# A change to a kernel

A Trainium2 kernel in Tile. Each change is traced through the code before it is run; then its result is given, and at the end why.

## The inputs

From the reference program:

~~~python
D_MODEL = 1024
BATCH = 1
SEQ = 1024
DEPTH = 1
N_MEM = 256
D_MIX = D_MODEL
ML_HEADS = 4
ML_DH = D_MIX // 2 // ML_HEADS
ML_W = ML_HEADS * ML_DH
ML_CHUNK = 64
CONV_W = 4
FX_HEADS = 8
FX_DH = (D_MIX - ML_W) // FX_HEADS
FX_W = FX_HEADS * FX_DH
Q_BLOCK = 128
X_HEADS = 4
X_DH = D_MODEL // X_HEADS
D_FF = 4 * D_MODEL
EPS = 1e-6
IN_SIZES = (2 * ML_W, ML_W, ML_W, ML_HEADS, ML_HEADS, FX_W, FX_W, FX_W, FX_HEADS)
IN_COLS = 4 * ML_W + 2 * ML_HEADS + 3 * FX_W + FX_HEADS
kernel_name = "hymba_mlstm_fox_hybrid"
_drawn_inputs = setup_inputs
def setup_inputs(seed: int = 0) -> dict:
    key = jax.random.key(seed)
    ks = jax.random.split(key, 24)
    f32 = jnp.float32
    def w(k, shape, fan_in):
        return jax.random.normal(k, shape, f32) * (fan_in ** -0.5)
    def gain(k, shape):
        return 1.0 + 0.1 * jax.random.normal(k, shape, f32)
    def small(k, shape):
        return 0.01 * jax.random.normal(k, shape, f32)
    return {
        "x": jax.random.normal(ks[0], (BATCH, SEQ, D_MODEL), f32),
        "mem": jax.random.normal(ks[1], (BATCH, N_MEM, D_MODEL), f32),
        "ln1": gain(ks[2], (DEPTH, D_MODEL)),
        "w_in": w(ks[3], (DEPTH, D_MODEL, IN_COLS), D_MODEL),
        "ml_conv_w": w(ks[4], (DEPTH, CONV_W, 2 * ML_W), CONV_W),
        "ml_conv_b": small(ks[5], (DEPTH, 2 * ML_W)),
        "ml_b_i": small(ks[6], (DEPTH, ML_HEADS)),
        "ml_b_f": 3.0 + 0.1 * jax.random.normal(ks[7], (DEPTH, ML_HEADS), f32),
        "ml_norm": gain(ks[8], (DEPTH, ML_W)),
        "fx_b_f": 3.0 + 0.1 * jax.random.normal(ks[9], (DEPTH, FX_HEADS), f32),
        "w_out": w(ks[10], (DEPTH, D_MIX, D_MODEL), D_MIX),
        "ln_x": gain(ks[11], (DEPTH, D_MODEL)),
        "ln_mem": gain(ks[12], (DEPTH, D_MODEL)),
        "w_xq": w(ks[13], (DEPTH, D_MODEL, D_MODEL), D_MODEL),
        "w_xkv": w(ks[14], (DEPTH, D_MODEL, 2 * D_MODEL), D_MODEL),
        "w_xo": w(ks[15], (DEPTH, D_MODEL, D_MODEL), D_MODEL),
        "ln2": gain(ks[16], (DEPTH, D_MODEL)),
        "w_ff1": w(ks[17], (DEPTH, D_MODEL, D_FF), D_MODEL),
        "w_ff2": w(ks[18], (DEPTH, D_FF, D_MODEL), D_FF),
        "ln_f": gain(ks[19], (D_MODEL,)),
    }
def setup_inputs(seed=0):
    import zlib
    import numpy as np
    out = dict(_drawn_inputs(seed))
    spreads = {}
    factors = {'ml_conv_b': 8.0,
     'ml_b_i': 64.0,
     'ml_b_f': 30.192,
     'fx_b_f': 31.696,
     'ln_x': 5.23,
     'ln_mem': 3.704}
    for name, (base, spread) in spreads.items():
        noise = np.random.default_rng([zlib.crc32(name.encode()), seed]).standard_normal(out[name].shape)
        drawn = base * np.exp(spread * noise) if base else spread * noise
        out[name] = __import__('jax').numpy.asarray(drawn.astype(out[name].dtype))
    for name, factor in factors.items():
        out[name] = (out[name] * factor).astype(out[name].dtype)
    return out
~~~

## The kernel

This version passes the check below.

~~~python
from contextlib import ExitStack
import numpy as np
import concourse.bass as bass
import concourse.tile as tile
from concourse import mybir
from concourse._compat import with_exitstack
F32 = mybir.dt.float32
F32R = mybir.dt.float32r
AF = mybir.ActivationFunctionType
ALU = mybir.AluOpType
PSUM = bass.MemoryType.PSUM
DRAM = bass.MemoryType.DRAM
P = 128
T = 1024
TH = 512
D = 1024
KT = D // P
NM = 256
MLH = 4
FXH = 8
FXD = 64
XH = 4
DFF = 4096
KX = 1
CA, CB = {0: (2, 2), 1: (1, 2), 2: (1, 4)}[KX]
EPS = 1e-6
BIG = 1e30
def log1p_poly(degree=11):
    n = 400
    t = np.cos(np.pi * (np.arange(n) + 0.5) / n)
    x = (t + 1) / 2
    c = np.polynomial.chebyshev.Chebyshev.fit(x, np.log1p(x) / x, degree - 1, domain=[0, 1])
    return [float(v) for v in c.convert(kind=np.polynomial.Polynomial).coef[::-1]]
@with_exitstack
def hybrid_layer(ctx: ExitStack, tc: tile.TileContext, a: dict, out: bass.AP):
    nc = tc.nc
    v, s, g = nc.vector, nc.scalar, nc.gpsimd
    pool = ctx.enter_context(tc.tile_pool(name="sb", bufs=1))
    psum = ctx.enter_context(tc.tile_pool(name="ps", bufs=1, space=PSUM))
    dram = ctx.enter_context(tc.tile_pool(name="dr", bufs=1, space=DRAM))
    count = [0]
    def name(tag):
        count[0] += 1
        return f"{tag}_{count[0]}"
    def sb(tag, shape, bufs, dt=F32):
        return pool.tile(shape, dt, tag=tag, name=name(tag), bufs=bufs)
    def act(dt=F32R):
        return sb("act", [P, 8, TH], 6, dt)
    BUFS = dict(a=1, b=2, c=2, d=2, e=2, f=2, p=2, y=1)
    def w4(shape=(P, 1024), dt=F32):
        t = sb("w4", [P, 1024], 9, dt)[: shape[0]]
        return t.rearrange("p (a b) -> p a b", b=shape[2]) if len(shape) == 3 else t
    def z4():
        return sb("z4", [P, T + 3], 2)
    def w2(tag, n=512, dt=F32, p=P):
        return sb("r_" + tag, [P, 512], BUFS[tag], dt)[:p, :n]
    def col(tag, n=1, bufs=3):
        return sb("c_" + tag, [P, 8], bufs)[:, :n]
    def ps_tile(tag, bufs, width=512):
        return psum.tile([P, width], F32, tag=tag, name=name(tag), bufs=bufs)
    def sc():
        return ps_tile("sc", 2, 1024)
    def tp():
        return ps_tile("tp", 2)
    def ov_():
        return ps_tile("ov", 1)
    turn = [0]
    banks = ["tp", "mm", "tp"]
    def mm():
        tag = banks[turn[0] % len(banks)]
        turn[0] += 1
        return ps_tile(tag, 1 if tag == "mm" else 2)
    def const(n, shape, dt=F32):
        return pool.tile(shape, dt, tag=n, name=n, bufs=1)
    load = nc.sync.dma_start
    ones = const("ones", [P, 1])
    g.memset(ones, 1.0)
    ident = const("ident", [P, P])
    g.memset(ident, 1.0)
    g.affine_select(out=ident, in_=ident, pattern=[[-1, P]], compare_op=ALU.is_equal, fill=0.0, base=0, channel_multiplier=1)
    BF16 = mybir.dt.bfloat16
    identb = const("identb", [P, P], BF16)
    v.tensor_copy(identb, ident)
    causal = const("causal", [P, P], BF16)
    g.memset(causal, 0.0)
    g.affine_select(out=causal, in_=causal, pattern=[[-1, P]], compare_op=ALU.is_ge, fill=-BIG, base=0, channel_multiplier=1)
    half = const("half", [P, 8])
    g.memset(half, -0.5)
    vec = const("vec", [P, a["vec"].shape[1]])
    def split(hi, lo, src, scale=None):
        if scale is None:
            s.activation(hi, src, AF.Copy)
            v.tensor_tensor(out=lo, in0=src, in1=hi.bitcast(F32), op=ALU.subtract)
        else:
            s.activation(hi, src, AF.Copy, scale=scale)
            v.scalar_tensor_tensor(out=lo, in0=src, scalar=scale, in1=hi.bitcast(F32), op0=ALU.mult, op1=ALU.subtract)
    aid = [v]
    spare = {}
    def rotate(*tags):
        spare[tags] = spare.get(tags, -1) + 1
        return w2(tags[spare[tags] % len(tags)])
    def weights(src, n=1024):
        return weight_parts(weight_load(src, n))
    def weight_load(src, n=1024):
        raw = sb("wr", [P, 1024], 2)[:, :n]
        load(raw, src)
        return raw
    def weight_parts(raw):
        n = raw.shape[1]
        hi = sb("wh", [P, 1024], 3, F32R)[:, :n]
        lo = sb("wl", [P, 1024], 3, F32R)[:, :n]
        parts = 2 if aid[0] is g else 1
        for i in range(parts):
            c = slice(i * n // parts, (i + 1) * n // parts)
            s.activation(hi[:, c], raw[:, c], AF.Copy)
        for i in range(parts):
            c = slice(i * n // parts, (i + 1) * n // parts)
            aid[0].tensor_tensor(out=lo[:, c], in0=raw[:, c], in1=hi[:, c].bitcast(F32), op=ALU.subtract)
        return hi, lo
    def mm3(ps, w, x, first, last):
        nc.tensor.matmul(ps, w[1], x[0], start=first, stop=False)
        nc.tensor.matmul(ps, w[0], x[1], start=False, stop=False)
        nc.tensor.matmul(ps, w[0], x[0], start=False, stop=last)
    def both(pair, f):
        return f(pair[0]), f(pair[1])
    def rsqrt_cols(out_, sums, scale, n):
        var = col("var", n)
        v.tensor_scalar(out=var, in0=sums, scalar1=scale, scalar2=EPS, op0=ALU.mult, op1=ALU.add)
        y = col("y", n)
        g.tensor_tensor(out=y, in0=var, in1=half[:, :n], op=ALU.pow)
        t = col("t", n)
        v.tensor_tensor(out=t, in0=y, in1=y, op=ALU.mult)
        v.tensor_tensor(out=t, in0=t, in1=var, op=ALU.mult)
        v.tensor_scalar(out=t, in0=t, scalar1=-0.5, scalar2=1.5, op0=ALU.mult, op1=ALU.add)
        v.tensor_tensor(out=out_, in0=y, in1=t, op=ALU.mult)
    def spread(ps, cols, n):
        for t in range(n):
            nc.tensor.matmul(ps[:, t * P : (t + 1) * P], cols[:, t : t + 1].broadcast_to([P, P]), ident, start=True, stop=True)
    def sum_cols(ps, src, n):
        for t in range(n):
            nc.tensor.matmul(ps[:, t : t + 1], src[:, t * P : (t + 1) * P], ones, start=True, stop=True)
    def square_sum(acc, x, first, by=s, add=v):
        sq = acc if first else w2("c")[:, : x.shape[-1]]
        if by is s:
            s.activation(sq, x, AF.Square)
        else:
            by.tensor_tensor(out=sq, in0=x, in1=x, op=ALU.mult)
        if not first:
            add.tensor_tensor(out=acc, in0=sq, in1=acc, op=ALU.add)
    def rsqrt_row(acc, r, nt, parts=1):
        ps = ov_()
        for t in range(nt):
            for e in range(parts):
                at = (e * nt + t) * P
                nc.tensor.matmul(ps[:, t : t + 1], acc[:, at : at + P], ones, start=e == 0, stop=e == parts - 1)
        rsqrt_cols(r, ps[:, :nt], 1.0 / D, nt)
        rb = ov_()
        spread(rb, r, nt)
        return rb[:, : nt * P]
    def norm_spread(x):
        acc = w2("b")
        for k in range(KT):
            square_sum(acc, x[:, k], k == 0)
        return rsqrt_row(acc, col("r", 4), 4)
    def norm_split(x, gain, hi, lo):
        rb = norm_spread(x)
        for k in range(KT):
            h = w2("f")
            v.scalar_tensor_tensor(out=h, in0=x[:, k], scalar=vec[:, gain + k : gain + k + 1], in1=rb, op0=ALU.mult, op1=ALU.mult)
            split(hi[:, k], lo[:, k], h)
    row = const("row", [P, T])
    rcol = const("rcol", [P, 8])
    def proj(w, x, tiles, kn=KT, order=None, into=None):
        wv = both(w, lambda t: t.rearrange("p (k c) -> p k c", k=kn))
        for half, n in order or [(hf, n) for n in range(tiles) for hf in range(2)]:
            ps = mm() if into is None else into
            for k in range(kn):
                mm3(ps, both(wv, lambda t: t[:, k, n * P : (n + 1) * P]), both(x[half], lambda t: t[:, k]), k == 0, k == kn - 1)
            yield n, half, ps
    VEC = {}
    at = 0
    for n_, w_ in (("ln1", 8), ("ln_x", 8), ("ln_mem", 8), ("ln2", 8), ("ln_f", 8), ("conv_w", 32), ("conv_b", 8), ("ml_norm", 4), ("b_i", 1), ("b_f", 1)):
        VEC[n_] = at
        at += w_
    load(vec, a["vec"])
    kxd = dram.tile([XH, P, 2, 2, NM], F32, name="kxd")
    vxd = dram.tile([XH, P, 2, 2, NM], F32, name="vxd")
    hmd = dram.tile([P, 2, KT, NM], F32, name="hmd")
    row_m = const("row_m", [P, NM])
    rcol_m = const("rcol_m", [P, 2])
    def mem_prepare():
        acc = w2("b")
        for i in range(KT // 2):
            raw = w2("f")
            load(raw.rearrange("p (k c) -> p k c", k=2), a["mem"][:, 2 * i : 2 * i + 2])
            square_sum(acc, raw, i == 0)
            hi = w2("p", dt=F32R)
            for e in range(2):
                c = slice(e * NM, e * NM + NM)
                gain = vec[:, VEC["ln_mem"] + 2 * i + e :][:, 0:1]
                split(hi[:, c], raw[:, c].bitcast(F32R), raw[:, c], gain)
            for p_, t in enumerate((hi.bitcast(F32), raw)):
                load(hmd[:, p_, 2 * i : 2 * i + 2], t.rearrange("p (k c) -> p k c", k=2))
        s.activation(row_m, rsqrt_row(acc, rcol_m, 2, 2), AF.Copy)
    def mem_keys(hm, n):
        w = both(weights(a["w_xk"][n]), lambda t: t.rearrange("p (k c) -> p k c", k=KT))
        ps = mm()
        for k in range(KT):
            mm3(ps[:, :NM], both(w, lambda t: t[:, k]), (hm[:, 0, k], hm[:, 1, k]), k == 0, k == KT - 1)
        lo = w2("p", NM)
        with tc.high_priority():
            v.tensor_tensor(out=lo, in0=ps[:, :NM], in1=row_m, op=ALU.mult)
        hi = w2("p", NM, F32R)
        split(hi, lo.bitcast(F32R), lo)
        load(kxd[n // 2, :, 0, n % 2], hi.bitcast(F32))
        load(kxd[n // 2, :, 1, n % 2], lo)
    def mem_values(hm, hd):
        ws = [both(weights(a["w_xv"][hd, i]), lambda t: t.rearrange("p (k c) -> p k c", k=4)) for i in range(2)]
        for t in range(2):
            ps = mm()[:, :NM]
            for k in range(KT):
                x = (hm[:, 0, k, t * P : (t + 1) * P], hm[:, 1, k, t * P : (t + 1) * P])
                mm3(ps, x, both(ws[k // 4], lambda z: z[:, k % 4]), k == 0, k == KT - 1)
            o = w2("p", dt=F32R).rearrange("p (e c) -> p e c", e=2)
            with tc.high_priority():
                split(o[:, 0], o[:, 1], ps, rcol_m[:, t : t + 1])
            load(vxd[hd, :, :, t], o.bitcast(F32))
    xa = act(F32)
    xb = [w4((P, 2, TH)) for _ in range(4)]
    xs = [[xa[:, k] for k in range(KT)], [xb[k // 2][:, k % 2] for k in range(KT)]]
    h = [(act(), act()), (act(), act())]
    mv = (act(), act())
    def mv_sink(t, c, ps):
        split(mv[0][:, t, c * 256 : c * 256 + 256], mv[1][:, t, c * 256 : c * 256 + 256], ps, rcol[:, t : t + 1])
    def load_x(hf, i):
        for k in range(4 * i, 4 * i + 4):
            load(xs[hf][k], a["x"][:, k, hf * TH : hf * TH + TH])
    raws = []
    for i in range(2):
        raws.append(weight_load(a["w_mv"][0, i]))
        load_x(0, i)
    for i in range(2):
        load_x(1, i)
    wg_raw = z4()[:, : KT * 16].rearrange("p (k c) -> p k c", k=KT)
    load(wg_raw, a["w_gate"])
    accs = []
    ws = []
    tiles = []
    def cut_x(hf, i, by):
        for k in range(4 * i, 4 * i + 4):
            split(h[hf][0][:, k], h[hf][1][:, k], xs[hf][k], vec[:, VEC["ln1"] + k :][:, 0:1])
            if by is not None:
                square_sum(accs[hf], xs[hf][k], k == 0, by)
    def first_values(hf, i):
        for t in range(4):
            for k in range(4 * i, 4 * i + 4):
                x = both(h[hf], lambda z: z[:, k, t * P : (t + 1) * P])
                mm3(tiles[hf][t], x, both(ws[i], lambda z: z[:, k % 4]), k == 0, k == KT - 1)
    def factors(hf):
        s.activation(row[:, hf * TH : hf * TH + TH], rsqrt_row(accs[hf], rcol[:, 4 * hf : 4 * hf + 4], 4), AF.Copy)
    for hf in range(2):
        wide = sc()
        tiles.append([wide[:, 0:256], wide[:, 512:768], mm()[:, 0:256], mm()[:, 0:256]])
        accs.append(w2("b"))
    for i in range(2):
        cut_x(0, i, g)
        ws.append(both(weight_parts(raws[i]), lambda t: t.rearrange("p (k c) -> p k c", k=4)))
        first_values(0, i)
    factors(0)
    for i in range(2):
        cut_x(1, i, None)
    for t in range(4):
        mv_sink(t, 0, tiles[0][t])
    for i in range(2):
        first_values(1, i)
    for k in range(KT):
        square_sum(accs[1], xs[1][k], k == 0)
    factors(1)
    for t in range(4, 8):
        mv_sink(t, 0, tiles[1][t - 4])
    GW = 12
    wg = w4((P, KT, P), F32R)
    g.memset(wg.bitcast(F32), 0.0)
    for src, dst in ((slice(0, 4), 0), (slice(4, 16), 64)):
        n_ = src.stop - src.start
        split(wg[:, :, dst : dst + n_], wg[:, :, dst + 32 : dst + 32 + n_], wg_raw[:, :, src])
    lf = w4((GW, T))
    ii = w4((GW, T))
    for hf in range(2):
        ps = mm()
        for k in range(KT):
            for p_ in (1, 0):
                nc.tensor.matmul(ps, wg[:, k], h[hf][p_][:, k], start=k == 0 and p_ == 1, stop=k == KT - 1 and p_ == 0)
        sl = slice(hf * TH, hf * TH + TH)
        for dst, q, b in ((ii, 0, "b_i"), (lf, 64, "b_f")):
            t = w2("c", p=GW)
            s.activation(t, ps[q + 32 : q + 32 + GW], AF.Copy)
            v.tensor_tensor(out=t, in0=ps[q : q + GW], in1=t, op=ALU.add)
            v.tensor_tensor(out=t, in0=t, in1=row[:GW, sl], op=ALU.mult)
            v.tensor_scalar(out=dst[:, sl], in0=t, scalar1=vec[0:GW, VEC[b] : VEC[b] + 1], scalar2=None, op0=ALU.add)
    e = w4((GW, T))
    s.activation(e, lf, AF.Abs)
    s.activation(e, e, AF.Exp, scale=-1.0)
    poly = log1p_poly()
    q = w4((GW, T))
    v.tensor_scalar(out=q, in0=e, scalar1=poly[0], scalar2=poly[1], op0=ALU.mult, op1=ALU.add)
    v.tensor_tensor(out=q, in0=q, in1=e, op=ALU.mult)
    for c in poly[2:]:
        v.scalar_tensor_tensor(out=q, in0=q, scalar=c, in1=e, op0=ALU.add, op1=ALU.mult)
    v.scalar_tensor_tensor(out=lf, in0=lf, scalar=0.0, in1=q, op0=ALU.min, op1=ALU.subtract)
    on = w4((GW, T))
    g.memset(on, 1.0)
    cum = e
    v.tensor_tensor_scan(out=cum, data0=on, data1=lf, initial=0.0, op0=ALU.mult, op1=ALU.add)
    rel = q
    v.tensor_tensor(out=rel, in0=ii, in1=cum, op=ALU.subtract)
    run = ii
    v.tensor_tensor_scan(out=run[0:MLH], data0=rel[0:MLH], data1=rel[0:MLH], initial=0.0, op0=ALU.max, op1=ALU.max)
    top = lf
    v.tensor_tensor(out=top[0:MLH], in0=cum[0:MLH], in1=run[0:MLH], op=ALU.add)
    neg = on
    v.tensor_scalar(out=neg[0:MLH], in0=run[0:MLH], scalar1=-1.0, scalar2=None, op0=ALU.mult)
    rows = dram.tile([MLH, T], F32, name="rows")
    load(rows, neg[0:MLH])
    gcol = const("gcol", [P, 8, MLH])
    emc = const("emc", [P, 8, MLH])
    for dst, src in ((gcol, rel), (emc, top)):
        tps = ov_()
        for j in range(8):
            nc.tensor.transpose(tps[:, j * MLH : (j + 1) * MLH], src[0:MLH, j * P : (j + 1) * P], ident[:MLH, :MLH])
        s.activation(dst.rearrange("p a b -> p (a b)"), tps[:, : 8 * MLH], AF.Copy if dst is gcol else AF.Exp, scale=1.0 if dst is gcol else -1.0)
    decay = dram.tile([2, 2, GW, T], F32, name="decay")
    cut = (w4(dt=F32R)[:GW], w4(dt=F32R)[:GW])
    for sign in range(2):
        split(cut[0], cut[1], cum, 1.0 - 2.0 * sign)
        for p_ in range(2):
            load(decay[sign, p_], cut[p_].bitcast(F32))
    def token_major(w_src, sink, cs=(0, 1)):
        for c in cs:
            ws = [both(weights(w_src[c, i]), lambda t: t.rearrange("p (k c) -> p k c", k=4)) for i in range(2)]
            for t in range(8):
                hf, tt = divmod(t, 4)
                ps = mm()[:, 0:256]
                for k in range(KT):
                    x = both(h[hf], lambda z: z[:, k, tt * P : (tt + 1) * P])
                    mm3(ps, x, both(ws[k // 4], lambda z: z[:, k % 4]), k == 0, k == KT - 1)
                sink(t, c, ps)
    def conv_silu(n, hi, lo):
        w = weights(a["w_in"][n])
        z = z4()
        g.memset(z[:, 0:3], 0.0)
        for _, hf, ps in proj(w, h, 1):
            v.tensor_tensor(out=z[:, 3 + hf * TH : 3 + hf * TH + TH], in0=ps, in1=row[:, hf * TH : hf * TH + TH], op=ALU.mult)
        y = z4()[:, :T]
        cw = VEC["conv_w"] + 4 * n
        v.tensor_scalar(out=y, in0=z[:, 0:T], scalar1=vec[:, cw : cw + 1], scalar2=vec[:, VEC["conv_b"] + n : VEC["conv_b"] + n + 1], op0=ALU.mult, op1=ALU.add)
        for j in range(1, 4):
            v.scalar_tensor_tensor(out=y, in0=z[:, j : j + T], scalar=vec[:, cw + j : cw + j + 1], in1=y, op0=ALU.mult, op1=ALU.add)
        t = z[:, 0:T]
        s.activation(t, y, AF.Tanh, scale=0.5)
        v.scalar_tensor_tensor(out=y, in0=t, scalar=1.0, in1=y, op0=ALU.add, op1=ALU.mult)
        split(hi, lo, y, 0.5)
    mix = dram.tile([2, 2, P, KT, TH], F32, name="mix")
    def ml_head(hd, q, k, og):
        fac = col("fac", 8)
        nums = []
        dens = col("dens", 8)
        sqs = col("sqs", 8)
        for hf in range(2):
            nmb = w2("a")
            load(nmb, rows[hd : hd + 1, hf * TH : hf * TH + TH].broadcast_to([P, TH]))
            num = ov_()
            acc = w2("b")
            last = 4 * hf + 3
            for j in range(last + 1):
                d0 = max(0, j - 4 * hf)
                c0 = min(d0 * P, 256)
                if j % 2 == 0:
                    spp = sc()
                sp = spp[:, j % 2 * 512 : j % 2 * 512 + 512]
                ks = both(k, lambda z: z[:, j * P : (j + 1) * P])
                mm3(sp[:, c0:], ks, both(q, lambda z: z[:, hf * TH + c0 : hf * TH + TH]), True, True)
                wt = acc if j == 0 else w2("c")
                s.activation(wt[:, c0:], nmb[:, c0:], AF.Exp, bias=gcol[:, j, hd : hd + 1])
                if j >= 4 * hf:
                    n_ = d0 * P + P - c0
                    g.affine_select(out=wt[:, c0 : c0 + n_], in_=wt[:, c0 : c0 + n_], pattern=[[1, n_]], compare_op=ALU.is_ge, fill=0.0, base=c0 - d0 * P, channel_multiplier=-1)
                v.scalar_tensor_tensor(out=wt[:, c0:], in0=sp[:, c0:], scalar=float(P) ** -0.5, in1=wt[:, c0:], op0=ALU.mult, op1=ALU.mult)
                wh, wl = w2("d", dt=F32R), w2("e", dt=F32R)
                split(wh[:, c0:], wl[:, c0:], wt[:, c0:])
                if j:
                    g.tensor_tensor(out=acc[:, c0:], in0=wt[:, c0:], in1=acc[:, c0:], op=ALU.add)
                mm3(num[:, c0:], both(mv, lambda z: z[:, j, hd * P : (hd + 1) * P]), (wh[:, c0:], wl[:, c0:]), j == 0, j == last)
            nsb = w2("f")
            s.activation(nsb, num, AF.Copy)
            sq = w2("c")
            s.activation(sq, num, AF.Square)
            ps = sc()
            sum_cols(ps[:, 0:4], acc, 4)
            sum_cols(ps[:, 4:8], sq, 4)
            s.activation(dens[:, 4 * hf : 4 * hf + 4], ps[:, 0:4], AF.Abs)
            v.tensor_copy(sqs[:, 4 * hf : 4 * hf + 4], ps[:, 4:8])
            nums.append(nsb)
        v.tensor_tensor(out=dens, in0=dens, in1=emc[:, :, hd], op=ALU.max)
        rd = col("rd", 8)
        v.reciprocal(rd, dens)
        v.tensor_tensor(out=sqs, in0=sqs, in1=rd, op=ALU.mult)
        v.tensor_tensor(out=sqs, in0=sqs, in1=rd, op=ALU.mult)
        rsqrt_cols(fac, sqs, 1.0 / P, 8)
        v.tensor_tensor(out=fac, in0=fac, in1=rd, op=ALU.mult)
        for hf in range(2):
            fb = sc()[:, :TH]
            spread(fb, fac[:, 4 * hf : 4 * hf + 4], 4)
            y = nums[hf]
            v.scalar_tensor_tensor(out=y, in0=y, scalar=vec[:, VEC["ml_norm"] + hd : VEC["ml_norm"] + hd + 1], in1=fb, op0=ALU.mult, op1=ALU.mult)
            v.scalar_tensor_tensor(out=y, in0=og[:, hf * TH : hf * TH + TH], scalar=1.0, in1=y, op0=ALU.add, op1=ALU.mult)
            yh, yl = w2("y", dt=F32R), y.bitcast(F32R)
            split(yh, yl, y, 0.5)
            load(mix[hf, 0, :, hd], yh.bitcast(F32))
            load(mix[hf, 1, :, hd], yl.bitcast(F32))
    fqk = dram.tile([2, 2, 4, P, T], F32, name="fqk")
    def fx_project(which, n):
        w = weights(a["w_in"][12 + 4 * which + n])
        for _, hf, ps in proj(w, h, 1):
            lo = w2("p")
            v.scalar_tensor_tensor(out=lo, in0=ps, scalar=1.0 if which else FXD ** -0.5, in1=row[:, hf * TH : hf * TH + TH], op0=ALU.mult, op1=ALU.mult)
            hi = w2("p", dt=F32R)
            split(hi, lo.bitcast(F32R), lo)
            load(fqk[which, 0, n, :, hf * TH : hf * TH + TH], hi.bitcast(F32))
            load(fqk[which, 1, n, :, hf * TH : hf * TH + TH], lo)
    fv = []
    def fv_sink(t, c, ps):
        if c == 0:
            fv.append(w4((P, FXH, P), F32R))
        o = fv[t][:, 4 * c : 4 * c + 4]
        split(o[:, :, 0:FXD], o[:, :, FXD:], ps.rearrange("p (h c) -> p h c", h=4), rcol[:, t : t + 1])
    def ml_project(hd):
        q = (w4(dt=F32R), w4(dt=F32R))
        k = (w4(dt=F32R), w4(dt=F32R))
        conv_silu(hd, *q)
        conv_silu(MLH + hd, *k)
        og = w4()
        for _, hf, ps in proj(weights(a["w_in"][8 + hd]), h, 1):
            o = og[:, hf * TH : hf * TH + TH]
            v.tensor_tensor(out=o, in0=ps, in1=row[:, hf * TH : hf * TH + TH], op=ALU.mult)
            s.activation(o, o, AF.Tanh, scale=0.5)
        return q, k, og
    token_major(a["w_mv"], mv_sink, (1,))
    mem_prepare()
    ready = ml_project(0)
    for hd in range(MLH):
        ml_head(hd, *ready)
        if hd < MLH - 1:
            ready = ml_project(hd + 1)
        fx_project(0, hd)
        fx_project(1, hd)
    token_major(a["w_fv"], fv_sink)
    stacks = []
    for _ in range(2):
        t = act().rearrange("p a b -> p (a b)").rearrange("p (i c) -> p i c", i=4)
        g.memset(t[0:FXD, 2:4].bitcast(F32), 0.0)
        g.memset(t[32:34, 2].bitcast(F32), 1.0)
        g.memset(t[0:2, 3].bitcast(F32), 1.0)
        stacks.append(t)
    def fx_load(hd):
        n, e = divmod(hd, 2)
        hs = stacks[hd % 2]
        rng = slice(e * FXD, e * FXD + FXD)
        lo_, up = slice(0, FXD), slice(FXD, P)
        for rows_, i, which, part in ((lo_, 0, 0, 0), (up, 0, 0, 1), (lo_, 1, 1, 0), (up, 1, 1, 0), (up, 2, 0, 0), (up, 3, 1, 1)):
            load(hs[rows_, i].bitcast(F32), fqk[which, part, n, rng, :])
        for at_, i, sign in ((0, 2, 0), (32, 3, 1)):
            load(hs[at_ : at_ + 2, i].bitcast(F32), decay[sign, :, MLH + hd, :])
    def fx_scores(hd, hf):
        qs, kh, qs2, kl = (stacks[hd % 2][:, i] for i in range(4))
        pt = act(F32).rearrange("p a b -> p (a b)").rearrange("p (i c) -> p i c", i=4)
        for d in range(4):
            i = 4 * hf + d
            wid = (i + 1) * P
            it = slice(i * P, (i + 1) * P)
            mx, den, rden = col("mx"), col("den"), col("rden")
            sp = sc()
            for c0 in range(0, wid, 512):
                c1 = min(c0 + 512, wid)
                c2 = max(c1, c0 + 256)
                nc.tensor.matmul(sp[:, c0:c2], qs2[:, it], kl[:, c0:c2], start=True, stop=False)
                nc.tensor.matmul(sp[:, c0:c2], qs[:, it], kh[:, c0:c2], start=False, stop=c1 < wid)
            nc.tensor.matmul(sp[:, wid - P : wid], identb, causal, start=False, stop=True)
            v.tensor_reduce(out=mx, in_=sp[:, :wid], axis=mybir.AxisListType.X, op=ALU.max, negate=True)
            s.activation(pt[:, d, :wid], sp[:, :wid], AF.Exp, bias=mx, accum_out=den)
            v.reciprocal(rden, den)
            g.tensor_scalar(out=pt[:, d, :wid], in0=pt[:, d, :wid], scalar1=rden, scalar2=1.0, op0=ALU.mult, op1=ALU.mult)
        return pt
    def fx_values(hd, hf, pt, om):
        rng = slice(hd % 2 * FXD, hd % 2 * FXD + FXD)
        last = 4 * hf + 3
        ov = ov_()
        for j in range(last + 1):
            d0 = max(0, j - 4 * hf)
            c0 = min(d0 * P, 256)
            ps = tp()
            for d in range(d0, 4):
                nc.tensor.transpose(ps[:, d * P : (d + 1) * P], pt[:, d, j * P : (j + 1) * P], ident)
            ph, pl = w2("d", dt=F32R), w2("e", dt=F32R)
            if d0 == 3:
                g.memset(ph[:, 256:384].bitcast(F32), 0.0)
                g.memset(pl[:, 256:384].bitcast(F32), 0.0)
            split(ph[:, d0 * P :], pl[:, d0 * P :], ps[:, d0 * P :])
            vt = fv[j][:, hd]
            nc.tensor.matmul(ov[:, c0:], vt, pl[:, c0:], start=j == 0, stop=False)
            nc.tensor.matmul(ov[:, c0:], vt, ph[:, c0:], start=False, stop=j == last)
        t = w2("c")
        s.activation(t[0:FXD], ov[FXD:], AF.Copy)
        v.tensor_tensor(out=om[hf][rng], in0=ov[0:FXD], in1=t[0:FXD], op=ALU.add)
    x1d = dram.tile([2, P, KT, TH], F32, name="x1d")
    def mix_load(k0, k1, hf):
        t = act().rearrange("p (e k) c -> p e k c", e=2)
        for p_ in range(2):
            load(t[:, p_, : k1 - k0].bitcast(F32), mix[hf, p_, :, k0:k1])
        return [(t[:, 0, k], t[:, 1, k]) for k in range(k1 - k0)]
    def mix_tile(k, hf):
        t = z4()[:, :T].bitcast(F32R).rearrange("p (e c) -> p e c", e=2)
        for p_ in range(2):
            load(t[:, p_].bitcast(F32), mix[hf, p_, :, k])
        return t[:, 0], t[:, 1]
    def out_proj(w_src, src, hf, sink):
        kn = len(src)
        per = w_src.shape[2] // (kn * P)
        for n in range(KT):
            if n % per == 0:
                w = both(weights(w_src[n // per], kn * per * P), lambda t: t.rearrange("p (k c) -> p k c", k=kn))
            at_ = n % per * P
            ps = mm()
            for k in range(kn):
                mm3(ps, both(w, lambda t: t[:, k, at_ : at_ + P]), src[k], k == 0, k == kn - 1)
            sink(n, hf, ps)
    def half_sink(n, hf, ps):
        t = rotate("p", "a")
        load(t, a["x"][:, n, hf * TH : hf * TH + TH])
        with tc.high_priority():
            v.tensor_tensor(out=t, in0=ps, in1=t, op=ALU.add)
        load(x1d[hf, :, n], t)
    hm = act().rearrange("p a b -> p (a b)").rearrange("p (e k c) -> p e k c", e=2, k=KT)
    load(hm.bitcast(F32), hmd)
    mix_ml = [mix_load(0, MLH, 0)]
    banks[:] = ["mm"]
    fx_load(0)
    fx_load(1)
    MIXB = (6, 0)
    groups = [(hd, hf) for hd in range(FXH) for hf in range(2)]
    pts = {groups[0]: fx_scores(*groups[0])}
    for at, (hd, hf) in enumerate(groups):
        if at + 1 < len(groups):
            pts[groups[at + 1]] = fx_scores(*groups[at + 1])
        if hf and hd + 2 < FXH:
            fx_load(hd + 2)
        if (hd, hf) == MIXB:
            mix_ml.append(mix_load(0, MLH, 1))
        if hd % 2 == 0 and hf == 0:
            om = [w2("f"), w2("f")]
        fx_values(hd, hf, pts.pop((hd, hf)), om)
        if hd % 2:
            hi, lo = w2("y", dt=F32R), om[hf].bitcast(F32R)
            split(hi, lo, om[hf])
            load(mix[hf, 0, :, MLH + hd // 2], hi.bitcast(F32))
            load(mix[hf, 1, :, MLH + hd // 2], lo.bitcast(F32))
    aid[0] = g
    for n in range(8):
        mem_keys(hm, n)
    for n in range(XH):
        mem_values(hm, n)
    for hf in range(2):
        more = [mix_tile(k, hf) for k in range(MLH, MLH + KX)]
        out_proj(a["w_out_a"], mix_ml[hf] + more, hf, half_sink)
    aid[0] = v
    banks[:] = ["mm", "tp", "tp"]
    mix_fx = [mix_load(MLH + KX, KT, hf) for hf in range(2)]
    h2 = []
    for hf in range(2):
        hi, lo = act(), act()
        acc = w2("b")
        def full_sink(n, hf, ps):
            t = rotate("p", "d", "e")
            load(t, x1d[hf, :, n])
            v.tensor_tensor(out=t, in0=ps, in1=t, op=ALU.add)
            load(x1d[hf, :, n], t)
            split(hi[:, n], lo[:, n], t, vec[:, VEC["ln_x"] + n :][:, 0:1])
            square_sum(acc, t, n == 0, add=g)
        out_proj(a["w_out_b"], mix_fx[hf], hf, full_sink)
        s.activation(row[:, hf * TH : hf * TH + TH], rsqrt_row(acc, col("r", 4), 4), AF.Copy)
        h2.append((hi, lo))
    def cross_head(hd, hf, oh, ol):
        kx, vx = w4(dt=F32R), w4(dt=F32R)
        load(kx.bitcast(F32), kxd[hd].rearrange("p e k c -> p (e k c)"))
        load(vx.bitcast(F32), vxd[hd].rearrange("p e m c -> p (e m c)"))
        kx, vx = (t.rearrange("p (e k c) -> p e k c", e=2, k=2) for t in (kx, vx))
        vx_parts = (vx[:, 0], vx[:, 1])
        q = []
        qp = sc()
        for kk in range(2):
            t = w4(dt=F32R).rearrange("p (e c) -> p e c", e=2)
            for _, _, ps in proj(weights(a["w_xq"][2 * hd + kk]), h2, 1, order=[(hf, 0)], into=qp[:, kk * TH : kk * TH + TH]):
                qf = w2("f")
                v.scalar_tensor_tensor(out=qf, in0=ps, scalar=1.0 / 16.0, in1=row[:, hf * TH : hf * TH + TH], op0=ALU.mult, op1=ALU.mult)
                split(t[:, 0], t[:, 1], qf)
            q.append((t[:, 0], t[:, 1]))
        pts = [(w2("d", dt=F32R), w2("e", dt=F32R)) for _ in range(2)]
        pr = z4()[:, :T].rearrange("p (i c) -> p i c", i=4)
        den, rden, mxc = col("den", 4), col("rden", 4), col("mx", 4)
        sp = sc().rearrange("p (i c) -> p i c", i=4)
        for i in range(4):
            for kk in range(2):
                mm3(sp[:, i], both(q[kk], lambda z: z[:, i * P : (i + 1) * P]), (kx[:, 0, kk], kx[:, 1, kk]), kk == 0, kk == 1)
        v.tensor_reduce(out=mxc, in_=sp, axis=mybir.AxisListType.X, op=ALU.max, negate=True)
        for i in range(4):
            s.activation(pr[:, i], sp[:, i], AF.Exp, bias=mxc[:, i : i + 1], accum_out=den[:, i : i + 1])
        v.reciprocal(rden, den)
        for i in range(4):
            g.tensor_scalar(out=pr[:, i], in0=pr[:, i], scalar1=rden[:, i : i + 1], scalar2=1.0, op0=ALU.mult, op1=ALU.mult)
        for m in range(2):
            ps = tp()
            for i in range(4):
                nc.tensor.transpose(ps[:, i * P : (i + 1) * P], pr[:, i, m * P : (m + 1) * P], ident)
            split(*pts[m], ps)
        for kk in range(2):
            n = 2 * hd + kk
            ov = ov_()
            for m in range(2):
                mm3(ov, both(vx_parts, lambda z: z[:, m, kk * P : (kk + 1) * P]), pts[m], m == 0, m == 1)
            split(oh[:, n], ol[:, n], ov)
    os_ = []
    for hf in range(2):
        oh, ol = act(), act()
        for hd in range(XH):
            cross_head(hd, hf, oh, ol)
        os_.append((oh, ol))
    x2, h3 = [], []
    banks[:] = ["mm", "tp", "tp"]
    for hf in range(2):
        y = act(F32)
        for n in range(KT):
            for _, _, ps in proj(weights(a["w_xo"][n]), os_, 1, order=[(hf, 0)]):
                t = rotate("p", "y", "a")
                load(t, x1d[hf, :, n])
                v.tensor_tensor(out=y[:, n], in0=ps, in1=t, op=ALU.add)
        hi, lo = act(), act()
        norm_split(y, VEC["ln2"], hi, lo)
        h3.append((hi, lo))
        x2.append(y)
    NB = 8
    def ff_up(b):
        us = [(w4(dt=F32R), w4(dt=F32R)) for _ in range(4)]
        ws = {}
        order = [(n, hf) for n in range(4) for hf in range(2)]
        if b == 0:
            order = [(n, hf) for hf in range(2) for n in range(3)] + order[6:]
        for n, hf in order:
            if n not in ws:
                ws[n] = weights(a["w_ff1"][4 * b + n])
            for _, _, ps in proj(ws[n], h3, 1, order=[(hf, 0)]):
                sl = slice(hf * TH, hf * TH + TH)
                r = w2("b")
                s.activation(r, ps, AF.Relu)
                v.tensor_tensor(out=r, in0=r, in1=r, op=ALU.mult)
                split(us[n][0][:, sl], us[n][1][:, sl], r)
        return us
    def ff_down(b, us, halves):
        order = [(n, hf) for n in range(KT) for hf in halves]
        at = None
        for n, hf in order:
            if at != n // 2:
                at = n // 2
                w = both(weights(a["w_ff2"][b, at]), lambda t: t.rearrange("p (k c) -> p k c", k=4))
            ps = mm()
            for k in range(4):
                mm3(ps, both(w, lambda t: t[:, k, (n % 2) * P : (n % 2 + 1) * P]), both(us[k], lambda t: t[:, hf * TH : hf * TH + TH]), k == 0, k == 3)
            v.tensor_tensor(out=x2[hf][:, n], in0=ps, in1=x2[hf][:, n], op=ALU.add)
    for b in range(NB - 1):
        ff_down(b, ff_up(b), (0, 1))
    us = ff_up(NB - 1)
    w = {}
    ends = []
    def finish(acc, hf, c0, wid, parts):
        rb = rsqrt_row(acc, col("r", wid // P), wid // P, parts)
        at_ = slice(hf * TH + c0, hf * TH + c0 + wid)
        s.activation(row[:, at_], rb, AF.Copy)
        for k in range(0, KT, 2):
            y = x2[hf][:, k : k + 2, c0 : c0 + wid]
            by, rb_ = (v, rb) if k < (6 if c0 else 4 if hf else 0) else (g, row[:, at_])
            by.tensor_tensor(out=y, in0=y, in1=rb_.rearrange("p (o c) -> p o c", o=1).broadcast_to([P, 2, wid]), op=ALU.mult)
            load(out[:, k : k + 2, hf * TH + c0 : hf * TH + c0 + wid], y)
    for hf, c0, c1, order in ((0, 0, TH, range(KT)), (1, 0, 256, range(KT)), (1, 256, TH, (6, 7, 4, 5, 2, 3, 0, 1))):
        wid = c1 - c0
        parts = 1 if wid == TH else 2
        acc = w2("b")
        for n in order:
            if n // 2 not in w:
                w[n // 2] = both(weights(a["w_ff2"][NB - 1, n // 2]), lambda t: t.rearrange("p (k c) -> p k c", k=4))
            ps = mm()[:, :wid]
            for k in range(4):
                mm3(ps, both(w[n // 2], lambda t: t[:, k, (n % 2) * P : (n % 2 + 1) * P]), both(us[k], lambda t: t[:, hf * TH + c0 : hf * TH + c1]), k == 0, k == 3)
            y = x2[hf][:, n, c0:c1]
            v.tensor_tensor(out=y, in0=ps, in1=y, op=ALU.add)
            if n == order[-1] and parts == 2:
                s.activation(acc[:, wid:], y, AF.Square)
            else:
                square_sum(acc[:, :wid], y, n == order[0])
            s.activation(y, y, AF.Copy, scale=vec[:, VEC["ln_f"] + n :][:, 0:1])
            if hf == 0 or c0 == 0 and n < 2:
                if n % 2:
                    del w[n // 2]
            if ends and n == order[1]:
                finish(*ends.pop())
        ends.append((acc, hf, c0, wid, parts))
    finish(*ends.pop())
def _layout(i):
    f = lambda n: np.asarray(i[n])
    fm = lambda x: np.ascontiguousarray(x.T.reshape(8, 128, -1).transpose(1, 0, 2))
    vc = lambda x: x.reshape(-1, 128).T
    w_in = f("w_in")[0]
    o = np.cumsum([0, 1024, 512, 512, 4, 4, 512, 512, 512, 8])
    part = lambda n: w_in[:, o[n] : o[n + 1]]
    stat = lambda w, c=128: np.ascontiguousarray(w.reshape(w.shape[0] // 128, 128, w.shape[1] // c, c).transpose(2, 1, 0, 3)).reshape(w.shape[1] // c, 128, -1)
    mov = lambda w: np.ascontiguousarray(w.reshape(2, 4, 128, -1, 256).transpose(3, 0, 2, 1, 4)).reshape(-1, 2, 128, 1024)
    pad = lambda x: np.pad(x, (0, 128 - x.size))[:, None]
    vec = np.concatenate(
        [vc(f(n).reshape(-1)) for n in ("ln1", "ln_x", "ln_mem", "ln2", "ln_f")]
        + [f("ml_conv_w")[0].reshape(4, 8, 128).transpose(2, 1, 0).reshape(128, 32)]
        + [vc(f("ml_conv_b")[0]), vc(f("ml_norm")[0]), pad(f("ml_b_i")[0]), pad(np.concatenate([f("ml_b_f")[0], f("fx_b_f")[0]]))],
        axis=1,
    )
    xkv = f("w_xkv")[0]
    return {
        "x": fm(f("x")[0]),
        "mem": fm(f("mem")[0]),
        "vec": np.ascontiguousarray(vec),
        "w_gate": np.ascontiguousarray(np.concatenate([part(3), part(4), part(8)], axis=1).reshape(8, 128, 16).transpose(1, 0, 2)),
        "w_in": np.concatenate([stat(part(n)) for n in (0, 2, 5, 6)]),
        "w_mv": mov(part(1)),
        "w_fv": mov(part(7)),
        "w_out_a": stat(f("w_out")[0][: 128 * (MLH + KX)], 128 * CA),
        "w_out_b": stat(f("w_out")[0][128 * (MLH + KX) :], 128 * CB),
        "w_xq": stat(f("w_xq")[0]),
        "w_xk": stat(np.ascontiguousarray(xkv[:, :1024])),
        "w_xv": mov(xkv[:, 1024:]),
        "w_xo": stat(f("w_xo")[0]),
        "w_ff1": stat(f("w_ff1")[0]),
        "w_ff2": np.stack([stat(f("w_ff2")[0][512 * b : 512 * b + 512], 256) for b in range(8)]),
    }
def kernel(**inputs):
    import concourse.bacc as _bacc
    from concourse.bass_utils import run_bass_kernel_spmd as _run
    arrays = _layout(inputs)
    nc = _bacc.Bacc("TRN2", target_bir_lowering=False, num_devices=1)
    aps = {n: nc.dram_tensor(n, x.shape, mybir.dt.from_np(x.dtype), kind="ExternalInput").ap() for n, x in arrays.items()}
    out = nc.dram_tensor("out", [P, KT, T], F32, kind="ExternalOutput").ap()
    with tile.TileContext(nc, schedule_with_timeline_sim=True) as tc:
        hybrid_layer(tc, aps, out)
    r = _run(nc, [arrays], core_ids=[0])
    y = r.results[0]["out"]
    return np.ascontiguousarray(y.transpose(2, 1, 0)).reshape(1, T, D)
~~~

## The check

Each version is built for the chip and then run in the instruction-level simulator with its race detector on. The run must end, and the outputs must be finite and agree with the reference within bounds. A version can fail by a data race, a semaphore race, a deadlock, NaN or inf, wrong values, a read of memory that it has not written, or a refusal by the build. The simulator fills memory that was never written with NaN and refuses most reads of bytes that still belong to an earlier tile. Tile gives a tile its slot at its first write; tiles of one tag take their slots in the order in which the code first writes them, while other ready work may be reordered; a deadlock over slots is found when the kernel is built.

## Change 1, to the kernel above

~~~diff
--- before.py
+++ after.py
@@ -664,19 +664,99 @@
                 v.tensor_tensor(out=r, in0=r, in1=r, op=ALU.mult)
                 split(us[n][0][:, sl], us[n][1][:, sl], r)
         return us
-    def ff_down(b, us, halves):
-        order = [(n, hf) for n in range(KT) for hf in halves]
-        at = None
+    def pair(*tags):
+        if len(tags) == 1:
+            t = w4(dt=F32R).rearrange("p (k c) -> p k c", k=2)
+            return [t[:, 0], t[:, 1]]
+        return [w2(t, dt=F32R) for t in tags]
+    def ff_up7(b):
+        l11, l21, l22, lt1, lt2, lt3, lt4, h11, h21 = (pair("w") for _ in range(9))
+        ht1, ht2, ht3, ht4, h22 = pair("d", "d"), pair("e", "e"), pair("f", "f"), pair("p", "p"), pair("a", "y")
+        def sub(out_, x, y):
+            v.tensor_tensor(out=out_, in0=x, in1=y.bitcast(F32), op=ALU.subtract)
+        left_, right_ = {}, {}
+        ws = {}
+        order = [(n, hf) for n in range(4) for hf in range(2)]
+        if b == 0:
+            order = [(n, hf) for hf in range(2) for n in range(3)] + order[6:]
         for n, hf in order:
-            if at != n // 2:
-                at = n // 2
-                w = both(weights(a["w_ff2"][b, at]), lambda t: t.rearrange("p (k c) -> p k c", k=4))
-            ps = mm()
-            for k in range(4):
-                mm3(ps, both(w, lambda t: t[:, k, (n % 2) * P : (n % 2 + 1) * P]), both(us[k], lambda t: t[:, hf * TH : hf * TH + TH]), k == 0, k == 3)
-            v.tensor_tensor(out=x2[hf][:, n], in0=ps, in1=x2[hf][:, n], op=ALU.add)
-    for b in range(NB - 1):
-        ff_down(b, ff_up(b), (0, 1))
+            if n not in ws:
+                ws[n] = weights(a["w_ff1"][4 * b + n])
+            for _, _, ps in proj(ws[n], h3, 1, order=[(hf, 0)]):
+                i, k = divmod(n, 2)
+                r = z4()[:, :TH] if b == 0 and (i, hf) == (1, 0) else w2("b" if (i, hf) == (0, 1) else "c")
+                s.activation(r, ps, AF.Relu)
+                v.tensor_tensor(out=r, in0=r, in1=r, op=ALU.mult)
+                if (i, hf) == (0, 0):
+                    left_[k] = r
+                    split(h11[k], l11[k], r)
+                elif (i, hf) == (0, 1):
+                    right_[k] = r
+                    t = w2("c") if b else z4()[:, :TH]
+                    sub(t, r, left_[k])
+                    split(ht1[k], lt1[k], t)
+                elif (i, hf) == (1, 0):
+                    split(h21[k], l21[k], r)
+                else:
+                    t = w2("c")
+                    sub(t, r, ht1[k])
+                    sub(t, t, lt1[k])
+                    split(ht2[k], lt2[k], t)
+                    split(h22[k], l22[k], r)
+                    sub(right_[k], r, right_[k])
+                    split(ht3[k], lt3[k], right_[k])
+                    sub(t, t, h21[k])
+                    sub(t, t, l21[k])
+                    split(ht4[k], lt4[k], t)
+        f = lambda hi, lo: [(hi[k], lo[k]) for k in range(2)]
+        return {1: f(h11, l11), 2: f(h21, l21), 3: f(h22, l22), 4: f(ht4, lt4), 5: f(ht1, lt1), 6: f(ht2, lt2), 7: f(ht3, lt3)}
+    def left(src):
+        q = weight_load(src).rearrange("p (q c) -> p q c", q=4)
+        q21, q11, q12, q22 = (q[:, i] for i in range(4))
+        sums = sb("wr", [P, 1024], 2).rearrange("p (q c) -> p q c", q=4)
+        s1, s2, s3, s4 = (sums[:, i] for i in range(4))
+        for o, x, y, op in ((s1, q21, q22, ALU.add), (s2, s1, q11, ALU.subtract), (s3, q11, q21, ALU.subtract), (s4, q12, s2, ALU.subtract)):
+            g.tensor_tensor(out=o, in0=x, in1=y, op=op)
+        hq = sb("z4", [P, T + 3], 2, F32R)[:, :768].rearrange("p (q c) -> p q c", q=3)
+        lq = sb("wl", [P, 1024], 3, F32R)[:, :768].rearrange("p (q c) -> p q c", q=3)
+        split(hq, lq, q[:, 1:])
+        hs, ls = (sb(t, [P, 1024], 3, F32R).rearrange("p (q c) -> p q c", q=4) for t in ("wh", "wl"))
+        split(hs, ls, sums)
+        f = lambda hi, lo, i: both((hi, lo), lambda t: t[:, i].rearrange("p (k c) -> p k c", k=2))
+        return {1: f(hq, lq, 0), 2: f(hq, lq, 1), 3: f(hs, ls, 3), 4: f(hq, lq, 2), 5: f(hs, ls, 0), 6: f(hs, ls, 1), 7: f(hs, ls, 2)}
+    def ff_down7(b, rights):
+        ahead = [left(a["w_ff2q"][b, 0])]
+        for m in range(4):
+            lefts = ahead.pop()
+            if m < 3:
+                ahead.append(left(a["w_ff2q"][b, m + 1]))
+            x11, x12, x21, x22 = (x2[j][:, 2 * m + i] for i in range(2) for j in range(2))
+            banks7 = [z[:, i * TH : i * TH + TH] for z in (sc(), sc()) for i in range(2)] + [ov_(), ps_tile("mm", 1), tp()]
+            todo = {1: (x11, None, True), 5: (None, x21, True), 2: (x11, None, False), 6: (x22, None, False), 3: (x12, None, False), 7: (None, x12, True), 4: (None, x21, False)}
+            for n, i in enumerate((1, 5, 2, 6, 3, 7, 4) if m == 0 else (1, 5, 2, 6, 3, 7, 4)):
+                ps = banks7[n]
+                for k in range(2):
+                    mm3(ps, both(lefts[i], lambda t: t[:, k]), rights[i][k], k == 0, k == 1)
+                more, less, again = todo[i]
+                if again:
+                    t = w2("b" if i == 1 else "c")
+                    s.activation(t, ps, AF.Copy)
+                if more is not None:
+                    v.tensor_tensor(out=more, in0=ps, in1=more, op=ALU.add)
+                else:
+                    v.tensor_tensor(out=less, in0=less, in1=ps, op=ALU.subtract)
+                if again:
+                    g.tensor_tensor(out=x22, in0=x22, in1=t, op=ALU.add)
+    banks[:] = ["tp"]
+    for op in (ALU.subtract, ALU.add):
+        for m in range(4):
+            x22 = x2[1][:, 2 * m + 1]
+            for x in (x2[1][:, 2 * m], x2[0][:, 2 * m + 1]):
+                g.tensor_tensor(out=x, in0=x, in1=x22, op=op)
+        if op == ALU.subtract:
+            for b in range(NB - 1):
+                ff_down7(b, ff_up7(b))
+    banks[:] = ["mm", "tp", "tp"]
     us = ff_up(NB - 1)
     w = {}
     ends = []
@@ -695,7 +775,7 @@
         acc = w2("b")
         for n in order:
             if n // 2 not in w:
-                w[n // 2] = both(weights(a["w_ff2"][NB - 1, n // 2]), lambda t: t.rearrange("p (k c) -> p k c", k=4))
+                w[n // 2] = both(weights(a["w_ff2"][n // 2]), lambda t: t.rearrange("p (k c) -> p k c", k=4))
             ps = mm()[:, :wid]
             for k in range(4):
                 mm3(ps, both(w[n // 2], lambda t: t[:, k, (n % 2) * P : (n % 2 + 1) * P]), both(us[k], lambda t: t[:, hf * TH + c0 : hf * TH + c1]), k == 0, k == 3)
@@ -722,6 +802,7 @@
     part = lambda n: w_in[:, o[n] : o[n + 1]]
     stat = lambda w, c=128: np.ascontiguousarray(w.reshape(w.shape[0] // 128, 128, w.shape[1] // c, c).transpose(2, 1, 0, 3)).reshape(w.shape[1] // c, 128, -1)
     mov = lambda w: np.ascontiguousarray(w.reshape(2, 4, 128, -1, 256).transpose(3, 0, 2, 1, 4)).reshape(-1, 2, 128, 1024)
+    quarters = lambda w: np.ascontiguousarray(w.reshape(2, 2, 128, -1, 2, 128)[[0, 0, 1, 1], :, :, :, [1, 0, 0, 1]].transpose(3, 2, 0, 1, 4)).reshape(-1, 128, 1024)
     pad = lambda x: np.pad(x, (0, 128 - x.size))[:, None]
     vec = np.concatenate(
         [vc(f(n).reshape(-1)) for n in ("ln1", "ln_x", "ln_mem", "ln2", "ln_f")]
@@ -745,7 +826,8 @@
         "w_xv": mov(xkv[:, 1024:]),
         "w_xo": stat(f("w_xo")[0]),
         "w_ff1": stat(f("w_ff1")[0]),
-        "w_ff2": np.stack([stat(f("w_ff2")[0][512 * b : 512 * b + 512], 256) for b in range(8)]),
+        "w_ff2q": np.stack([quarters(f("w_ff2")[0][512 * b : 512 * b + 512]) for b in range(7)]),
+        "w_ff2": stat(f("w_ff2")[0][512 * 7 :], 256),
     }
 def kernel(**inputs):
     import concourse.bacc as _bacc
~~~

### Trace

1. Hunks in order.
 - `pair` takes one F32R `w4` tile cut in two, or two `w2` tiles.
 - `ff_up7` replaces the first seven `ff_up` calls. It touches tags `w4`, `a`, `b`, `c`, `d`, `e`, `f`, `p`, `y`, `z4`, `wr`, `wh`, `wl` and, in PSUM, `tp`.
 - `left` loads quarters into `wr` and writes `z4`, `wl`, `wh`.
 - `ff_down7` uses two `sc`, one `ov`, one `mm` and one `tp` tile, and updates `x2`.
 - The `for op in` loop changes the basis of `x2` before and after the blocks.
 - `banks` becomes `["tp"]`, then returns to three entries.
 - The tail reads `a["w_ff2"][n // 2]`. The layout adds `quarters` and `w_ff2q`, and `w_ff2` shrinks.

2. Host layout. `w` is [512, 1024], reshaped to (ik 2, k 2, p 128, m 4, io 2, c 128). The two index lists are separated by slices, so numpy puts their axis first: (q 4, k 2, p 128, m 4, c 128). `transpose(3, 2, 0, 1, 4)` gives (m, p, q, k, c), then [4, 128, 1024]. The (ik, io) pairs are (0,1), (0,0), (1,0), (1,1). With L indexed by output then contraction, these are L21, L11, L12, L22, which matches `q21, q11, q12, q22`. Stacking gives [7, 4, 128, 1024], and `b` runs 0 to 6. The tail array is `stat` of [512, 1024] with c=256, which is [4, 128, 1024], so index n//2 in 0..3 is in bounds.

3. Left factors. `s1`=L21+L22, `s2`=s1-L11, `s3`=L11-L21, `s4`=L12-s2. `hq` holds L11, L12, L22 at 0, 1, 2. The map 1, 2, 4 takes 0, 1, 2, and 3, 5, 6, 7 take s4, s1, s2, s3. Each [P,256] is split into k=2 by 128, which is what `t[:, k]` needs.

4. Right factors. `i, k = divmod(n, 2)` matches the row split 256*ik+128*k. T1=R12-R11 comes from `sub(t, r, left_[k])`. T2=R22-T1 comes from `r - ht1 - lt1`. T3=R22-R12 comes from `sub(right_[k], r, right_[k])`. T4=T2-R21 comes from the two last subtractions. Is every name written first? For b=0 the order is (0,0),(1,0),(2,0),(0,1),(1,1),(2,1),(3,0),(3,1). `left_[1]` is written second and read fifth; `h21[1]` is written at (3,0) and read at (3,1). For b>0 both halves of each n follow each other. No read precedes its write.

5. Does the product sum come out? The first pass makes stored x12 and x21 equal to the true value minus x22. Adding to x22 alone then adds to all three true blocks.
 - P1: x11 and all three.
 - P2: x11.
 - P6: `(x22, None, False)`, all three.
 - P5: all three, minus x21, so it reaches C12 and C22.
 - P7: all three, minus x12, so it reaches C21 and C22.
 - P3: x12. P4: subtracted from x21.
 The result is C11=P1+P2, C12=P1+P6+P5+P3, C21=P1+P6+P7-P4, C22=P1+P6+P5+P7. Expanding C21: the T3 and T4 terms leave L21·R11+L22·R21, as the Winograd form gives. The second pass adds x22 back once, after b=6, since the blocks run only under `if op == ALU.subtract`. The tuple order `for i ... for j` gives x12=`x2[1][:, 2m]` and x21=`x2[0][:, 2m+1]`, the same two that the basis change touches.

6. `w4`. `pair("w")` occurs nine times against 9 slots, with h and l tiles of [P,1024]. The earlier cross-attention `w4` tiles have only finished work as readers. Block b+1's first writes wait for block b's products, which do not wait for block b+1. The last `ff_up` takes 8. It closes.

7. `c`, `b` and `z4` in `ff_up7`. For b>0: left_[0] and t(0,1) are two `c`; left_[1] takes the slot of left_[0], whose last reader was that sub. At (2,1), r and t are two. For b=0: left_[0] and left_[1] fill `c`; (2,0) and t(0,1), t(1,1) go to `z4`, each dead after its split; r(2,1) and t(2,1) take both `c` after the left tiles end. (3,0) is `z4`. `b` holds right_[0] and right_[1] until T3, with no third `b` between them. In `ff_down7`, `b` and `c` hold only short copies. The singles `a` and `y` get one tile each, and `d`, `e`, `f`, `p` two each. Their previous readers are earlier norm, residual or cross-attention work and, for b>0, the products of the block before.

8. `wl`, 3 slots. Does `left(m+1)` before the products of m close a cycle? The sequence is lq0, ls0, lq1, ls1. ls1 is the fourth and needs one of the three slots free; the first to come free is that of ls0, whose last reader is product 7 of m=0, which is later in the code. What do those products wait on? They need lefts 0, the rights, and seven PSUM banks, none written by ls1. Even with the vector queue stopped at ls1, the seven products of m=0 write seven different banks and need no evacuation of m=0 itself. The banks' former tiles (m=3 of the block before, `ff_up7` or, at b=0, the work before the blocks) are evacuated by vector and scalar work earlier in the code. So product 7 finishes, ls0 is released, and ls1 proceeds. For m=1, ls2 waits for ls1 in the same way; the evacuations of m=0 precede left(2). It stalls but has no cycle.

9. `wr`, 2 slots: q0, sums0, q1, sums1. q1 waits for sums0 to be computed and hq0/lq0 to be cut; sums1 waits for ls0. sums2 waits for ls1, which step 8 closes. `wh` has one tile per left, two alive against 3. `z4` has hq(m) and hq(m+1), two alive. hq(m+2) comes after the products of m. In `ff_up7` at b=0 three `wh`/`wl` pairs are alive and the fourth comes after n=0 is finished.

10. PSUM. 2×2 + 2 + 1 + 1 = 8 banks, unchanged. `sc` gives n=0..3, `ov` 4, `mm` 5, `tp` 6, each 512 fp32 wide. The Trainium skill (PSUM) says a start flag clears the whole 2 KiB bank over the written quadrants; each product is alone in its bank, so no open sum is cleared. The scalar copy and the vector add read one bank. The PSUM page makes that a collision only if simultaneous, and Tile orders any same-bank pair of two engines within one tile.

11. Legality and order. The gpsimd operands are `wr`, `x2` and `b`/`c` tiles, all SBUF. Vector takes one PSUM input beside `x2`. The in-place subtractions have identical patterns. `hq` is F32R over 768 of 1027 columns; `q[:, 1:]` is [P,3,256] with the same shape. `y.bitcast(F32)` on an F32 tile keeps the size. x22 is written by gpsimd for P1 and P5, then by vector for P6, then by gpsimd for P7; these are tracked tile accesses. No tag widens, so no space sum is needed.

12. Values. Each factor, the sums included, is cut into hi and lo with three matmuls, so sums are not narrowed to one F32R value. One Winograd level adds a few fp32 roundings and some cancellation over seven blocks. The bound is not printed; the growth is a small factor.

13. Weighing. The algebra, the indices and every slot count close. The riskiest new access is the fourth `wl` tile in `left(m+1)`, closed by the seven separate banks in `banks7`, which let product 7 of m finish. The remaining doubt is the accuracy bound and scheduler behaviour around that stall. The forecast is a pass.

Verdict before the run: it passes the check (chance of passing: 83 in 100).

### Result

The version passed the check.

## Why change 1 passed

A near version deadlocked:

~~~text
DeadlockException: Deadlock detected!
Tile r_c_1802_9209 (needed by I-9210, InstActivation from kernel.py::688) is waiting for a slot of tag 'r_c' of pool 'sb' (bufs=2); all of that tag's slots are held by r_c_1792_9137, r_c_1797_9173.
Tile tp_1815_9326 (needed by I-9327, InstMatmult from kernel.py::121) is waiting for a slot of tag 'tp' of pool 'ps' (bufs=2); all of that tag's slots are held by tp_1801_9184, tp_1809_9278.
Tile wl_1829_9421 (needed by I-9423, InstTensorTensor from kernel.py::93) is waiting for a slot of tag 'wl' of pool 'sb' (bufs=3); all of that tag's slots are held by wl_1814_9323, wl_1823_9406, wl_1825_9410.
[cut]
~~~

From that version to this one (the hunks that bear on the fault; one other is left out):

~~~diff
--- before.py
+++ after.py
@@ -685,5 +685,5 @@
             for _, _, ps in proj(ws[n], h3, 1, order=[(hf, 0)]):
                 i, k = divmod(n, 2)
-                r = w2("b" if (i, hf) == (0, 1) else "c")
+                r = z4()[:, :TH] if b == 0 and (i, hf) == (1, 0) else w2("b" if (i, hf) == (0, 1) else "c")
                 s.activation(r, ps, AF.Relu)
                 v.tensor_tensor(out=r, in0=r, in1=r, op=ALU.mult)
@@ -693,5 +693,5 @@
                 elif (i, hf) == (0, 1):
                     right_[k] = r
-                    t = w2("c")
+                    t = w2("c") if b else z4()[:, :TH]
                     sub(t, r, left_[k])
                     split(ht1[k], lt1[k], t)
~~~

The easiest place to break is block 0 of `ff_up7`. Its order runs (0,0), (1,0), (2,0) before (0,1), so `left_[0]` and `left_[1]` hold both `c` slots until `sub(t, r, left_[k])`.

The near version drew the (2,0) `r` from `c`. That third tile waited for `left_[0]`. The reader that frees `left_[0]` writes `t = w2("c")`, a later tile of the same tag, so it could not get a slot first. Moving only (2,0) would not help: `t` would still need a `c` slot that only its own instruction frees.

The message matches: `r_c_1802_9209`, needed by an InstActivation, waits while `r_c_1792_9137` and `r_c_1797_9173` hold the slots. They are likely (2,0) and the two left tiles. The `tp` and `wl` waits are likely downstream.

In block 0 this version sends the `r` of (2,0) and (3,0), and the `t` of (0,1) and (1,1), to `z4()[:, :TH]`. The uses are brief, ended by a `split`. Later blocks interleave the halves, so at (0,1) `c` holds only `left_[0]` and the tile `t`. The deciding rule, first writes in tag order with a slot kept until its last reader, comes from the checker's stated rules and the code.

The trace in hindsight. Step 7 decided it: it counted `left_[0]` and `left_[1]` filling `c`, and put (2,0), t(0,1), t(1,1) and (3,0) in `z4`. Recounted, this holds. Step 13 ranked the fourth `wl` tile as riskiest; the near run's first listed wait is on `r_c`, though its `wl` wait appears too, likely as a consequence. Step 12 guessed at a bound that is not printed; the pass settles it for the check's inputs. The pass also settles the build's slot schedule, which step 13 left open, and the sign and index algebra of steps 2 to 5. Step 10's bank claim for the chip is not run.

To carry over. When a change keeps tiles alive across a reordered first block, count that tag's live tiles in that order, and include the output tile of the very instruction that frees one of them.
